# A change to a kernel

A Trainium2 kernel in Tile. Each change is traced through the code before it is run; then its result is given, and at the end why.

## The inputs

From the reference program:

~~~python
D_MODEL = 1024
BATCH = 1
SEQ = 1024
DEPTH = 1
HEAD_DIM = 64
CONV_CH = 256
CONV_WIDTH = 31
N_Q_HEADS = 12
N_KV_HEADS = 4
Q_PER_KV = N_Q_HEADS // N_KV_HEADS
NSA_WIDTH = N_Q_HEADS * HEAD_DIM
MIX_WIDTH = CONV_CH + NSA_WIDTH
KV_WIDTH = N_KV_HEADS * HEAD_DIM
CMP_LEN = 32
CMP_STRIDE = 16
CMP_HIDDEN = 256
SEL_BLOCK = 64
SEL_TOPK = 8
WINDOW = 512
Q_BLOCK = 64
N_BRANCH = 3
FORCED_BONUS = 1000.0
D_FF = -(-8 * D_MODEL // (3 * 256)) * 256
IN_COLS = 2 * CONV_CH + NSA_WIDTH + 6 * KV_WIDTH + N_BRANCH * N_Q_HEADS
EPS = 1e-6
kernel_name = "hymba_conformer_nsa_alibi_trunk"
_drawn_inputs = setup_inputs
def setup_inputs(seed: int = 0) -> dict:
    key = jax.random.key(seed)
    ks = jax.random.split(key, 20)
    f32 = jnp.float32
    def nrm(k, shape, scale):
        return jax.random.normal(k, shape, f32) * scale
    return {
        "x": nrm(ks[0], (BATCH, SEQ, D_MODEL), 1.0),
        "attn_norm": 1.0 + nrm(ks[1], (DEPTH, D_MODEL), 0.05),
        "w_in": nrm(ks[2], (DEPTH, D_MODEL, IN_COLS), D_MODEL ** -0.5),
        "conv_w": nrm(ks[3], (DEPTH, CONV_WIDTH, CONV_CH), CONV_WIDTH ** -0.5),
        "conv_b": nrm(ks[4], (DEPTH, CONV_CH), 0.01),
        "conv_ln_g": 1.0 + nrm(ks[5], (DEPTH, CONV_CH), 0.05),
        "conv_ln_b": nrm(ks[6], (DEPTH, CONV_CH), 0.01),
        "cmp_k_pe": nrm(ks[7], (DEPTH, CMP_LEN, HEAD_DIM), 0.1),
        "cmp_k_w1": nrm(ks[8], (DEPTH, CMP_LEN, HEAD_DIM, CMP_HIDDEN), (CMP_LEN * HEAD_DIM) ** -0.5),
        "cmp_k_w2": nrm(ks[9], (DEPTH, CMP_HIDDEN, HEAD_DIM), CMP_HIDDEN ** -0.5),
        "cmp_v_pe": nrm(ks[10], (DEPTH, CMP_LEN, HEAD_DIM), 0.1),
        "cmp_v_w1": nrm(ks[11], (DEPTH, CMP_LEN, HEAD_DIM, CMP_HIDDEN), (CMP_LEN * HEAD_DIM) ** -0.5),
        "cmp_v_w2": nrm(ks[12], (DEPTH, CMP_HIDDEN, HEAD_DIM), CMP_HIDDEN ** -0.5),
        "w_out": nrm(ks[13], (DEPTH, MIX_WIDTH, D_MODEL), MIX_WIDTH ** -0.5),
        "ffn_norm": 1.0 + nrm(ks[14], (DEPTH, D_MODEL), 0.05),
        "w_gate_up": nrm(ks[15], (DEPTH, D_MODEL, 2 * D_FF), D_MODEL ** -0.5),
        "w_down": nrm(ks[16], (DEPTH, D_FF, D_MODEL), D_FF ** -0.5),
        "final_norm": 1.0 + nrm(ks[17], (D_MODEL,), 0.05),
    }
def setup_inputs(seed=0):
    import zlib
    import numpy as np
    out = dict(_drawn_inputs(seed))
    spreads = {}
    factors = {'conv_b': 8.0,
     'conv_ln_g': 2.922,
     'conv_ln_b': 21.595,
     'cmp_k_pe': 38.743,
     'cmp_v_pe': 2.899}
    for name, (base, spread) in spreads.items():
        noise = np.random.default_rng([zlib.crc32(name.encode()), seed]).standard_normal(out[name].shape)
        drawn = base * np.exp(spread * noise) if base else spread * noise
        out[name] = jnp.asarray(drawn.astype(out[name].dtype))
    for name, factor in factors.items():
        out[name] = (out[name] * factor).astype(out[name].dtype)
    return out
~~~

## The kernel

This version passes the check below. Parts that the changes do not touch are left out, as marked.

~~~python
import itertools
import math
from contextlib import ExitStack, contextmanager
import numpy as np
import concourse.bass as bass
import concourse.tile as tile
from concourse import mybir
from concourse.masks import make_identity
from concourse._compat import with_exitstack
F32 = mybir.dt.float32
F32R = mybir.dt.float32r
AF = mybir.ActivationFunctionType
ALU = mybir.AluOpType
AX = mybir.AxisListType
PSUM = bass.MemoryType.PSUM
P = 128
T = 1024
DM = 1024
NT = T // P
KT = DM // P
CONV = 256
WIDTH = 31
HEADS = 12
GROUPS = 4
REP = HEADS // GROUPS
HD = 64
DFF = 2816
NF = DFF // P
EPS = 1e-6
SCALE = HD ** -0.5
BIG = 2.0 ** 96
BIG_C = 2.0 ** 104
CLAMP = 2.0 ** 90
FORCED = 1000.0
NEG = -1.0e30
C_Q = 2 * CONV
C_KC = C_Q + HEADS * HD
C_VC = C_KC + 256
C_KS = C_VC + 256
C_VS = C_KS + 256
C_KW = C_VS + 256
C_VW = C_KW + 256
C_G = C_VW + 256
WCH = 1096
def _slopes(n):
    def pow2(m):
        start = 2.0 ** (-8.0 / m)
        return [start ** (i + 1) for i in range(m)]
    c = 2 ** math.floor(math.log2(n))
    s = pow2(n) if c == n else pow2(c) + pow2(2 * c)[0::2][: n - c]
    return [float(v) for v in np.asarray(s, dtype=np.float32)]
SLOPES = _slopes(HEADS)
RATIO_B = 0.82
RATIO_C = 1.6
RATIO_D = 1.3
LEAD_C = 8.0
LEAD_D = -20.0
FIRST_B = 48
CMP_AT = (5, 8, 11, 14, 17, 20, 23, 25)
CMP_LAT = 3
CMP_PRE = 2
LEAD = 5.0
MIXLAT = 6.0
CMP_LAT2 = 2
TICK = 5.0
SLOW0 = 36
PACE_B = 4
ACCS = "zs"
# ... lines 69 to 71 left out
PACE_C = 0
CONV_LAG = 5.0
STAGE_GAPS = 5.0, 0.7, 10.0, 0.0
PIECES = 4
@with_exitstack
def tile_hymba(ctx: ExitStack, tc, x, attn_norm, w_in, conv_w, conv_b, conv_ln_g, conv_ln_b,
               cmp_k_pe, cmp_k_w1, cmp_k_w2, cmp_v_pe, cmp_v_w1, cmp_v_w2,
               w_out, ffn_norm, w_gate_up, w_down, final_norm, out):
    nc = tc.nc
    dve, act, pool, pe, sp = nc.vector, nc.scalar, nc.gpsimd, nc.tensor, nc.sync
    def open_pool(name, side):
        stack = ExitStack()
        return stack, stack.enter_context(tc.tile_pool(name=name, bufs=1, side=side, reuse_waits="tile"))
    cp = ctx.enter_context(tc.tile_pool(name="const", bufs=1, side="left"))
    wp = ctx.enter_context(tc.tile_pool(name="weights", bufs=3, side="left"))
    ps = ctx.enter_context(tc.tile_pool(name="psum", bufs=4, space=PSUM))
    BANKS = {"s": 2, "t": 3, "o": 1, "z": 2}
    ALL = "".join(c for k in range(3) for c in "stoz" if k < BANKS[c] and c != "z") + "zz"
    def bank(name, tag="z"):
        return ps.tile([P, 512], F32, tag=tag, name=name, bufs=BANKS[tag])
# ... lines 92 to 98 left out
    bias_d = tc.dram_tile([GROUPS, 16, 512], F32, name="bias_d")
    pc_d = tc.dram_tile([GROUPS, 4, P, 2 * REP * P], F32, name="pc_d")
    ident = cp.tile([P, P], F32, name="ident")
    make_identity(nc, ident)
    mhalf = cp.tile([P, 1], F32, name="mhalf")
    dve.memset(mhalf, -0.5)
    qsc = cp.tile([P, HEADS // 2], F32, name="qsc")
    for h in range(HEADS):
        pool.memset(qsc[(h % 2) * HD:(h % 2 + 1) * HD, h // 2:h // 2 + 1], -SCALE / SLOPES[h])
    slo = cp.tile([P, HEADS], F32, name="slo")
    for h in range(HEADS):
        pool.memset(slo[:, h:h + 1], SLOPES[h])
    gates = cp.tile([P, NT, 36], F32, name="gates")
    kc = cp.tile([P, GROUPS, 2, 64], F32R, name="kc")
    vcs = cp.tile([P, GROUPS, 2, HD], F32R, name="vcs")
    base = cp.tile([P, T + 384], F32, name="base")
    MM = 0.216
    def run(gen):
        for _ in gen:
            pass
    phase = [0, 0]
    lastpe = [None]
    def mm(*args, **kw):
        lastpe[0] = pe.matmul(*args, **kw)
    class Drive:
        def __init__(self):
            self.t, self.sides = 0.0, []
        def side(self, gen, at=0.0):
            self.sides.append([max(self.t, at), gen])
        def step(self, s):
            with tc.issue_after(lastpe[0].ins):
                d = next(s[1], None)
            if d is None:
                self.sides.remove(s)
            else:
                s[0] = self.t + d
        def run(self, main):
            for d in main:
                self.t += d
                for s in list(self.sides):
                    if s[0] <= self.t:
                        self.step(s)
        def rest(self):
            while self.sides:
                self.step(self.sides[0])
    def weave(main, fill, ratio, lead=0.0, slow=iter(())):
        due, tick = -lead, 0.0
        for d in main:
            due += d * (ratio[phase[0]] if isinstance(ratio, tuple) else ratio)
            while due > 0:
                d2 = next(fill, None)
                if d2 is None:
                    break
                if d2 < 0:
# ... lines 153 to 155 left out
            if ("conv", "in") in done and phase[1] >= SLOW0:
                tick += d
                while tick > TICK:
                    tick -= TICK
                    next(slow, None)
    class Feed:
        def __init__(self, loads, depth=3):
            self.loads, self.out, self.n, self.depth = loads, [], 0, depth
        def ahead(self, upto):
            while len(self.out) < min(upto, len(self.loads)):
                self.out.append(self.loads[len(self.out)]())
        def get(self, held=0):
            self.n += 1
            self.ahead(self.n - held + self.depth - 1)
            return self.out[self.n - 1]
    turn = [0, ACCS]
    def acc_bank(name):
        turn[0] += 1
        return bank(name, turn[1][turn[0] % len(turn[1])])
    pace = []
    def load_w(parts, a, b, eng=pool):
        raw = wp.tile([P, WCH], F32, tag="raw", name="w_raw", bufs=2)
        hi = wp.tile([P, WCH], F32R, tag="whi", name="w_hi")
        lo = wp.tile([P, WCH], F32R, tag="wlo", name="w_lo")
# ... lines 180 to 184 left out
        for c, src in parts:
            sp.dma_start(v[:, :, c:c + src.shape[-1]], src.rearrange("(k p) c -> p k c", p=P))
        act.copy(hi[:, :n], raw[:, :n])
        step = n // PIECES if eng is pool else n
        for c in range(0, n, step):
# ... lines 190 to 192 left out
    def split(hi, lo, src):
        return act.copy(hi, src), dve.tensor_sub(lo, src, hi.bitcast(F32))
    def norm_rows(dst, src, grow, p, tmp):
        ss = p.tile([P, 1], F32, tag="ss", name="ss", bufs=4)
        act.activation(tmp, src, AF.Square, accum_out=ss)
        rs = p.tile([P, 1], F32, tag="rs", name="rs", bufs=4)
        dve.tensor_scalar(rs, ss, 1.0 / DM, EPS, op0=ALU.mult, op1=ALU.add)
        pool.tensor_tensor(rs, rs, mhalf, op=ALU.pow)
        dve.scalar_tensor_tensor(dst, src, rs, grow, op0=ALU.mult, op1=ALU.mult)
        return rs
    def transpose_tile(src, hhi, hlo, col, tag="t"):
        for jj in range(2):
            b = bank("tp", tag)
            for k in range(4):
                pe.transpose(b[:, k * P:(k + 1) * P], src[:, (jj * 4 + k) * P:(jj * 4 + k + 1) * P], ident)
            b3 = b.rearrange("p (k t) -> p k t", k=4)
            done = split(hhi[jj][:, :, col:col + P], hlo[jj][:, :, col:col + P], b3)
        return done
    py_stack, py = open_pool("conv", "left")
    pm_stack, pm = open_pool("pm", "left")
    p1_stack, p1 = open_pool("p1", "left")
    p2_stack, p2 = open_pool("p2", "left")
    pa_stack, pa = open_pool("pa", "right")
    def a4(name):
        return pa.tile([P, DM], F32, tag="a4", name=name, bufs=3)
    def t3(shape, dt, name, bufs=3):
        return p1.tile(shape, dt, tag=name, name=name, bufs=bufs)
    def quarters(h, w):
        if h:
            return [pm.tile([P, 4, 512], F32R, tag=("act", "x1")[w], name="h1", bufs=2) for _ in range(2)]
        return [pa.tile([P, 4, 512], F32R, name=f"h0_{w}_{j}") for j in range(2)]
    hhi = [quarters(h, 0) for h in range(2)]
    hlo = [quarters(h, 1) for h in range(2)]
    def win_chunk(c0):
        return load_w([(0, w_in[0, :, c0:c0 + P])], KT, P)
    def value_loads(c0, g0, eng=pool):
        return [lambda kh=kh: load_w([(0, w_in[0, kh * 512:(kh + 1) * 512, c0:c0 + 256]),
                                      (256, w_in[0, kh * 512:(kh + 1) * 512, C_G + g0:C_G + g0 + 18])], 4, 274, eng)
                for kh in range(2)]
    def value_tile(ws, g0, dst, t):
# ... lines 233 to 242 left out
        vv = p1.tile([P, GROUPS, 2, HD], F32R, tag="vv", name="vv", bufs=2)
# ... lines 244 to 246 left out
    def value_gates(g0, hf):
        gt = gates[:, hf * 4:hf * 4 + 4, g0:g0 + 18]
        act.activation(gt, gt, AF.Exp, scale=-1.0)
        dve.tensor_scalar(gt, gt, 1.0, None, op0=ALU.add)
        dve.reciprocal(gt, gt)
    def values(feed, g0, dst, hf):
        ws = [feed.get(), feed.get(1)]
        for t in range(hf * 4, hf * 4 + 4):
            yield from value_tile(ws, g0, dst, t)
        value_gates(g0, hf)
    xts, head = [], []
    for t in range(6):
        if t < 4:
            if t % 2 == 0:
                x2 = pa.tile([P, 2, DM], F32, tag="xc", name="xt", bufs=2)
            xts.append(x2[:, t % 2, :])
        else:
            xts.append(p2.tile([P, DM], F32, tag="xt", name="xt", bufs=2))
# ... lines 265 to 273 left out
    for t in range(4):
# ... lines 275 to 277 left out
        if t == 1:
            x2 = pa.tile([P, 2, DM], F32, tag="xc", name="xt", bufs=2)
# ... lines 280 to 284 left out
    def late_rows():
        for t in range(4, 8):
            with tc.issue_after(rows_in[0].ins), tc.issue_after(rows_in[1].ins):
                late[:] = [norm_rows(xts[t], xts[t], grow, pa, a4("junk"))]
            yield 4.0
            transpose_tile(xts[t], hhi[1], hlo[1], (t % 4) * P)
# ... lines 291 to 300 left out
    cols = py.tile([P, P], F32, name="cols")
    dve.tensor_copy(cols, rt[:, :P])
    for c0, c1 in ((0, 2 * WIDTH), (2 * WIDTH + 2, 2 * WIDTH + 6)):
        dve.tensor_scalar(cols[:, c0:c1], rt[:, c0:c1], 0.5, None, op0=ALU.mult)
    cb = p1.tile([P, NT, 64], F32, name="cb")
    ft = p1.tile([P, NT, 16], F32, name="ft")
    def tables(late, gap):
# ... lines 308 to 310 left out
        yield gap
        pool.tensor_scalar(cb, cb, -15.5, None, op0=ALU.add)
        pool.affine_select(cb, cb, pattern=[[P, NT], [-16, 64]], compare_op=ALU.is_ge, fill=BIG_C,
                           base=-31, channel_multiplier=1)
# ... lines 315 to 344 left out
    def gemm_t(o, wh, wl, hf):
        n = 0
        for k in range(KT):
            for a, b in ((wh, hhi), (wl, hhi), (wh, hlo)):
                mm(o, a[:, k, :], b[hf][k // 4][:, k % 4, :], start=n == 0, stop=n == 3 * KT - 1)
                n += 1
                yield MM
    def project_d(feed, dst, row, halves, scaled=False):
        wh, wl = feed.get()
        for hf in halves:
            o = acc_bank("zo")
            yield from gemm_t(o, wh, wl, hf)
            zh = p1.tile([P, 512], F32R, tag="zh", name="zh", bufs=2)
            zl = p1.tile([P, 512], F32R, tag="zl", name="zl", bufs=2)
            if scaled:
                sc = qsc[:, row // P:row // P + 1]
                act.mul(zh, o, sc)
                dve.scalar_tensor_tensor(zl, o, sc, zh.bitcast(F32), op0=ALU.mult, op1=ALU.subtract)
            else:
                split(zh, zl, o)
            for i, z in ((0, zh), (1, zl)):
                sp.dma_start(dst[i, row:row + P, hf * 512:(hf + 1) * 512], z.bitcast(F32))
    def compress_in(feed, pe_col, out):
        ws = [feed.get(), feed.get(1)]
        xh = pa.tile([P, 8, GROUPS, 68], F32R, tag="xc", name="xh", bufs=2)
        xl = pa.tile([P, 8, GROUPS, 68], F32R, tag="xc", name="xl", bufs=2)
        for X in (xh, xl):
# ... lines 372 to 374 left out
        for hf in range(2):
            for m in range(2):
# ... lines 377 to 379 left out
                for g2 in range(2):
                    for l2 in range(2):
                        src = o[g2 * 64:(g2 + 1) * 64, :].rearrange("p (c j l) -> p j c l", j=8, l=2)[:, :, :, l2]
                        sl = slice(l2 * 64, (l2 + 1) * 64)
                        dh = xh[sl, :, m * 2 + g2, hf * 32:hf * 32 + 32]
                        dl = xl[sl, :, m * 2 + g2, hf * 32:hf * 32 + 32]
                        split(dh, dl, src)
        out.extend((xh, xl))
    def silu(u, th):
        act.activation(th, u, AF.Tanh)
        dve.scalar_tensor_tensor(u, th, 1.0, u, op0=ALU.add, op1=ALU.mult)
    def compress(xh, xl, feed, w2, tag, out):
        hs = [bank("h0", tag), bank("h1", tag)]
        n = 0
        for jc in range(4):
            wh, wl = feed.get()
            if jc == 1:
                w2r = pa.tile([P, 2, HD], F32, tag="w2r", name="w2r")
# ... lines 398 to 406 left out
        ah = pa.tile([P, 2, 256], F32R, tag="ah", name="ah")
        al = pa.tile([P, 2, 256], F32R, tag="al", name="al")
        for ht in range(2):
            bc = pa.tile([P, 1], F32, tag="bc", name="bc", bufs=2)
            dve.tensor_scalar(bc, hs[ht][:, 64:65], 0.5, None, op0=ALU.mult)
            af, th = [pa.tile([P, 256], F32, tag="af", name="af", bufs=2) for _ in range(2)]
            dve.tensor_scalar(af.rearrange("p (g n) -> p g n", g=GROUPS),
                              hs[ht][:, :264].rearrange("p (g n) -> p g n", g=GROUPS)[:, :, 0:64],
                              0.5, bc, op0=ALU.mult, op1=ALU.add)
            silu(af, th)
            split(ah[:, ht, :], al[:, ht, :], af)
        sp.dma_start(w2r, w2[0].rearrange("(t p) d -> p t d", p=P))
        w2h = pa.tile([P, 2, P], F32R, tag="w2h", name="w2h")
        w2l = pa.tile([P, 2, P], F32R, tag="w2l", name="w2l")
# ... lines 421 to 423 left out
    def compress_k(ah, al, w2h, w2l):
        o = bank("kc", "o")
        n = 0
        for ht in range(2):
            for a, b in ((w2h, ah), (w2l, ah), (w2h, al)):
                pe.matmul(o[:, :256], a[:, ht, :], b[:, ht, :], start=n == 0, stop=n == 5)
                n += 1
        split(kc[:, :, 0, :], kc[:, :, 1, :], o[:, :256].rearrange("p (g n) -> p g n", g=GROUPS))
    def compress_v(ah, al, w2h, w2l):
        o = bank("vc", "o")
        dup = pa.tile([P, 2, 2, GROUPS, 2, 64], F32R, tag="xc", name="dup", bufs=2)
# ... lines 435 to 447 left out
    tail = py.tile([P, 2, 30], F32, name="tail")
    pool.memset(tail, 0.0)
    def conv_loads():
        return [lambda c=c: win_chunk(c) for ct in range(2) for c in (CONV + ct * P, ct * P)]
    def conv_in(feed, hf, wide=False):
        y = py.tile([P, 2, 30 + 512], F32, tag="y", name="y")
        pool.tensor_copy(y[:, :, 0:30], tail)
        for ct in range(2):
# ... lines 456 to 460 left out
            sg = p1.tile([P, 512], F32, tag="zh", name="sg", bufs=2)
            act.activation(sg, os[0], AF.Tanh, scale=0.5)
            dve.scalar_tensor_tensor(y[:, ct, 30:], sg, 1.0, os[1], op0=ALU.add, op1=ALU.mult)
        if hf == 0:
            pool.tensor_copy(tail, y[:, :, 512:])
        ys[hf] = y
    ys = {}
    def conv_taps(hf):
        y = ys[hf]
        accs = [py.tile([P, 512], F32, tag="cacc", name="cacc", bufs=2) for _ in range(2)]
        for ct in range(2):
            ac = accs[ct]
            dve.tensor_scalar(ac, y[:, ct, 0:512], cols[:, ct:ct + 1], cols[:, 62 + ct:63 + ct], op0=ALU.mult,
                              op1=ALU.add)
            yield 0.0
            for w0 in range(1, WIDTH, 2):
                c2 = cols[:, 2 * w0 + ct:2 * w0 + ct + 3]
                if pace:
                    c2 = py.tile([P, 3], F32, tag="c2", name="c2", bufs=4)
                    pool.tensor_copy(c2, pace[-1])
                    pool.tensor_copy(c2, cols[:, 2 * w0 + ct:2 * w0 + ct + 3])
                for w in range(w0, w0 + 2):
                    c = 2 * (w - w0)
                    dve.scalar_tensor_tensor(ac, y[:, ct, w:w + 512], c2[:, c:c + 1], ac, op0=ALU.mult, op1=ALU.add)
                yield 0.0
        for _ in range(3):
            yield 0.0
        conv_accs[hf] = accs
    conv_accs = {}
    def conv_tail(hf):
        accs = conv_accs[hf]
        for q4 in range(4):
            t = hf * 4 + q4
            b = bank("cl", "t")
            for ct in range(2):
                pe.transpose(b[:, ct * P:(ct + 1) * P], accs[ct][:, q4 * P:(q4 + 1) * P], ident)
            st = py.tile([P, 6], F32, tag="st", name="st", bufs=2)
            dve.bn_stats(st, b[:, :256])
            mv = py.tile([P, 2], F32, tag="mv", name="mv", bufs=2)
            dve.bn_aggr(mv, st)
            rs = py.tile([P, 1], F32, tag="crs", name="crs", bufs=2)
            dve.tensor_scalar(rs, mv[:, 1:2], EPS, None, op0=ALU.add)
            pool.tensor_tensor(rs, rs, mhalf, op=ALU.pow)
            cn = py.tile([P, 256], F32, tag="cn", name="cn", bufs=2)
            dve.tensor_scalar(cn, b[:, :256], mv[:, 0:1], rs, op0=ALU.subtract, op1=ALU.mult)
            for _ in range(2):
                yield 0.0
            yield CONV_LAG
            b = bank("cm", "t")
            for ct in range(2):
                pe.transpose(b[:, ct * P:(ct + 1) * P], cn[:, ct * P:(ct + 1) * P], ident)
            cf, th = [py.tile([P, 2, P], F32, tag="cn", name="cf", bufs=2) for _ in range(2)]
            for ct in range(2):
                dve.tensor_scalar(cf[:, ct, :], b[:, ct * P:(ct + 1) * P], cols[:, 64 + ct:65 + ct],
                                  cols[:, 66 + ct:67 + ct], op0=ALU.mult, op1=ALU.add)
            silu(cf, th)
            m2 = [py.tile([P, 2, P], F32R, tag=f"m{i}", name="m2") for i in range(2)]
            split(m2[0], m2[1], cf)
            for i in range(2):
                sp.dma_start(mix_d[i, 0:256, t * P:(t + 1) * P].rearrange("(c p) t -> p c t", p=P), m2[i].bitcast(F32))
            yield 0.0
        done.add(("conv", hf))
    done = set()
    def cmp_stage(g, qt):
        i0 = qt * 2
        qc = t3([P, REP, 256], F32R, "qc", 1)
        for w in range(2):
            sp.dma_start(qc[w * 64:(w + 1) * 64].bitcast(F32),
                         q_d[w, g * 192:(g + 1) * 192, i0 * P:(i0 + 2) * P].rearrange("(r d) t -> d r t", d=HD))
        s = t3([P, 6, 64], F32, "cs", 2)
        s4 = s.rearrange("p (i r) n -> p i r n", r=REP)
        yield 0.0
        for il in range(2):
            sb = bank("sc", "s")
            for r in range(REP):
                pe.matmul(sb[:, r * P:(r + 1) * P], qc[:, r, il * P:(il + 1) * P], kc[:, g], start=True, stop=True)
            sb4 = sb[:, :384].rearrange("p (r c n) -> p r c n", r=REP, c=2)
            dve.tensor_tensor(s4[:, il], sb4[:, :, 0, :], cb[:, i0 + il, :].unsqueeze(1).to_broadcast([P, REP, 64]),
                              op=ALU.add)
            dve.tensor_tensor(s4[:, il], s4[:, il], sb4[:, :, 1, :], op=ALU.add)
        yield 0.7
        m = p1.tile([P, 6], F32, tag="cm", name="cm", bufs=3)
        dve.tensor_reduce(m, s, axis=AX.X, op=ALU.min)
        dve.tensor_scalar(m, m, CLAMP, None, op0=ALU.min)
        bm = p1.tile([P, 6], F32, tag="bm", name="bm", bufs=3)
        dve.tensor_tensor(bm.rearrange("p (i r) -> p i r", r=REP), m.rearrange("p (i r) -> p i r", r=REP),
                          slo[:, g * REP:(g + 1) * REP].unsqueeze(1).to_broadcast([P, 2, REP]), op=ALU.mult)
        l = p1.tile([P, 6], F32, tag="cl", name="cl", bufs=3)
        for u in range(6):
            act.activation(s[:, u, :], s[:, u, :], AF.Exp, scale=-SLOPES[g * REP + u % REP], bias=bm[:, u:u + 1],
                           accum_out=l[:, u:u + 1])
        dve.tensor_scalar(l, l, 1e-30, None, op0=ALU.max)
        dve.reciprocal(l, l)
        pool.tensor_tensor(s, s, l.unsqueeze(2).to_broadcast([P, 6, 64]), op=ALU.mult)
        pg = t3([P, 6, 64], F32, "pg", 2)
        gt = gates[:, i0:i0 + 2, g * 9:(g + 1) * 9].rearrange("p i (r b) -> p i r b", b=3)[:, :, :, 0]
        pool.tensor_tensor(pg.rearrange("p (i r) n -> p i r n", r=REP), s4,
                           gt.unsqueeze(3).to_broadcast([P, 2, REP, 64]), op=ALU.mult)
        yield None
        pct = t3([P, 3, 2, P], F32R, "pct", 2)
        pt = bank("pt", "t")
        for v in range(3):
            pe.transpose(pt[:, v * P:(v + 1) * P], pg[:, 2 * v:2 * v + 2, :], ident)
        yield 0.33
        pt3 = pt[:, :384].rearrange("p (v q) -> p v q", q=P)
        for e in range(2):
            src = pt3[e * 64:(e + 1) * 64]
            act.copy(pct[0:64, :, e, :], src)
            dve.tensor_sub(pct[64:128, :, e, :], src, pct[0:64, :, e, :].bitcast(F32))
        sp.dma_start(pc_d[g, qt], pct.bitcast(F32).rearrange("p v e q -> p (v e q)"))
        done.add(("pc", g, qt))
        if qt < 2:
            return
        im = p1.tile([P, 2, 64], F32, tag="im", name="im", bufs=2)
        pool.tensor_tensor(im, s4[:, :, 0, :], s4[:, :, 1, :], op=ALU.add)
        pool.tensor_tensor(im, im, s4[:, :, 2, :], op=ALU.add)
        ib = p1.tile([P, 2, 16], F32, tag="ib", name="ib", bufs=2)
        im4 = im.rearrange("p i (j n) -> p i j n", n=4)
        dve.tensor_reduce(ib, im4, axis=AX.X, op=ALU.add)
        dve.tensor_tensor(ib[:, :, 1:16], ib[:, :, 1:16], im4[:, :, 0:15, 3], op=ALU.add)
        dve.tensor_tensor(ib, ib, ft[:, i0:i0 + 2, :], op=ALU.add)
        us = p1.tile([P, 2, 16], F32, tag="us", name="us", bufs=4)
        for il in range(2):
            mx = p1.tile([P, 8], F32, tag="mx", name="mx", bufs=2)
            dve.max(mx, ib[:, il, :])
            dve.match_replace(us[:, il, :], mx, ib[:, il, :], 4.0 * NEG)
        dve.tensor_tensor(us, us, ib, op=ALU.is_equal)
        chosen[g].append(us)
        if qt == 3:
            yield None
            ut = bank("ut", "t")
            for v in range(4):
                pe.transpose(ut[0:16, v * P:(v + 1) * P], chosen[g][v // 2][:, v % 2, :], ident)
            bt = p1.tile([16, 512], F32, tag="bt", name="bt")
            yield 0.43
            dve.tensor_scalar(bt, ut[0:16, :], BIG, None, op0=ALU.mult)
            sp.dma_start(bias_d[g], bt)
            done.add(("bias", g))
    chosen = [[] for _ in range(GROUPS)]
    def attention(p, bufs, extra, ratio):
        parts = ((0, 1, 2, 3), (4, 5, 6, 7))
        steps = [(part, g, i, br) for part in range(2) for g in range(GROUPS) for i in parts[part] for br in (1, 0)]
        kt, vt, q2s, pcts, prs, accs, both = {}, {}, {}, {}, {}, {}, {}
        def size(st):
            i = st[2]
            return i + 1 if st[3] == 0 else min(i + 1, 5)
        def load_pair(g, i):
            q2 = p.tile([P, REP, 2 * P], F32R, tag="q", name="q2", bufs=bufs["q"])
            for w in range(2):
                sp.dma_start(q2[w * 64:(w + 1) * 64].bitcast(F32),
                             q_d[w, g * 192:(g + 1) * 192, i * P:(i + 2) * P].rearrange("(r d) t -> d r t", d=HD))
            for j in range(2):
                q2s[g, i + j] = [[q2[:, r, j * P:(j + 1) * P]] * 2 for r in range(REP)]
        def load(st):
            part, g, i, br = st
            hf = i // 4
            ns = parts[part][-1] + 1
            if i == parts[part][0]:
                assert not hf or (("kv", g // 2) in done and ("v", g // 2) in done)
                src = (ks_d, kw_d)[br]
                kk = p.tile([P, 2, T], F32R, tag=f"k{br}", name="kt", bufs=bufs["k"])[:, :, :ns * P]
                kf = kk.bitcast(F32)
                sl = src[:, g * 64:(g + 1) * 64, :ns * P].rearrange("w d t -> d w t")
                sp.dma_start(kf[0:64], sl)
                if br == 1 or not hf:
                    sp.dma_start(kf[64:128], sl)
                else:
                    sp.dma_start(kf[64:128, 0, :], sl[:, 0, :])
                    sp.dma_start(kf[64:80, 1, :], hot_d)
                kt[part, g, br] = kk
                vv = p.tile([P, NT, P], F32R, tag=f"v{br}", name="vt", bufs=bufs["v"])[:, :ns, :]
                sp.dma_start(vv.bitcast(F32), (vs_d, vw_d)[br][:ns * P, g, :].rearrange("(k p) d -> p k d", p=P))
                vt[part, g, br] = vv
            if br == 1 and not hf:
                if g == 0 and i == 0:
                    load_pair(g, 0)
                elif i == 1:
                    load_pair(g, 2)
                elif i == 3 and g + 1 < GROUPS:
                    load_pair(g + 1, 0)
            elif br == 1:
                cols_i = slice(i * P, (i + 1) * P)
                q2 = p.tile([P, 2, REP, P], F32R, tag="q", name="q2", bufs=bufs["q"])
                qf = q2.bitcast(F32)
                qs = [q_d[w, g * 192:(g + 1) * 192, cols_i].rearrange("(r d) t -> d r t", d=HD) for w in range(2)]
                sp.dma_start(qf[0:64, 0], qs[0])
                sp.dma_start(qf[64:128, 0], qs[1])
                sp.dma_start(qf[0:64, 1], qs[0])
                assert ("bias", g) in done
                il = i - 4
                sp.dma_start(qf[64:80, 1], bias_d[g, :, il * P:(il + 1) * P].unsqueeze(1).to_broadcast([16, REP, P]))
                q2s[g, i] = [[q2[:, w, r, :] for w in range(2)] for r in range(REP)]
        def load_pct(st):
            part, g, i, br = st
            assert ("pc", g, i // 2) in done
            pct = p.tile([P, REP * P], F32R, tag="pct2", name="pct", bufs=2)
            sp.dma_start(pct.bitcast(F32), pc_d[g, i // 2, :, (i % 2) * REP * P:(i % 2 + 1) * REP * P])
            pcts[g, i] = pct
        def scores(st, r):
            part, g, i, br = st
            hf = i // 4
            if r == 0:
                load(st)
            nk = size(st)
            k0 = i + 1 - nk
            n = nk * P
            cut = {5: 384, 7: 384}.get(nk, 512)
            edges = [0, n] if n <= 512 else [0, cut, n]
            if r == 0:
                prs[st] = [p.tile([P, REP], F32, tag="l3", name="l3", bufs=26)]
            l3 = prs[st][0]
            q2, kk_ = q2s[g, i][r], kt[part, g, br]
            if hf:
                pr = p.tile([P, T], F32, tag="pr", name="pr", bufs=bufs["pr"])
            else:
                if br == 1:
                    both[g, i, r] = p.tile([P, T], F32, tag="pr", name="pr", bufs=bufs["pr"])
                pr = both[g, i, r][:, (1 - br) * 512:(2 - br) * 512]
            m = 3.0e38
            dur = 0.0
            for a, e in zip(edges, edges[1:]):
                s = bank("s", "s")
                sv = s[:, :e - a]
                kk = slice(k0 * P + a, k0 * P + e)
                pe.matmul(sv, q2[0], kk_[:, 0, kk], start=True, stop=False)
                if br == 0 and hf:
                    pe.matmul(sv, q2[1][0:80], kk_[0:80, 1, kk], start=False, stop=True)
                else:
                    pe.matmul(sv, q2[0], kk_[:, 1, kk], start=False, stop=True)
                dur += 2 * max(0.107, (e - a) / 2400.0)
                mn = p.tile([P, 1], F32, tag="m", name="m", bufs=16)
                t0 = T if br and nk == 5 and a == 0 else T - n + a
                dve.tensor_tensor_reduce(pr[:, a:e], sv, base[:, t0:t0 + e - a], SLOPES[g * REP + r], m,
                                         ALU.add, ALU.min, mn)
                m = mn
            act.activation(pr[:, :n], pr[:, :n], AF.Exp, bias=m, scale=-1.0, accum_out=l3[:, r:r + 1])
            prs[st].append(pr)
            if r == REP - 1:
                pace.append(l3)
                dve.tensor_scalar(l3, l3, 1e-30, None, op0=ALU.max)
                dve.reciprocal(l3, l3)
                for r2 in range(REP):
                    x_ = prs[st][1 + r2][:, :n]
                    c = g * 9 + r2 * 3 + 1 + br
                    pool.tensor_scalar(x_, x_, l3[:, r2:r2 + 1], gates[:, i, c:c + 1], op0=ALU.mult, op1=ALU.mult)
            return dur
        def transposed(st, kk):
            pt = bank("pt", "t")
            for r in range(REP):
                pe.transpose(pt[:, r * P:(r + 1) * P], prs[st][1 + r][:, kk * P:(kk + 1) * P], ident)
            ph = p.tile([P, REP * P], F32R, tag="ph", name="ph", bufs=bufs["ph"])
            pl = p.tile([P, REP * P], F32R, tag="pl", name="pl", bufs=bufs["ph"])
            split(ph, pl, pt[:, :384])
            return ph, pl
        def product(st, kk, ph, pl):
            part, g, i, br = st
            nk = size(st)
            dur = 0.32
            if br == 1 and kk == 0:
                accs[g, i] = bank("o", "o")
                pe.matmul(accs[g, i][:, :384], vcs[:, g], pcts[g, i], start=True, stop=False)
                dur += 0.16
            o = accs[g, i]
            v = vt[part, g, br][:, i + 1 - nk + kk, :]
            last = br == 0 and kk == nk - 1
            pe.matmul(o[:, :384], v, ph, start=False, stop=False)
            pe.matmul(o[:, :384], v, pl, start=False, stop=last)
            if last:
                ou = p.tile([P, 384], F32, tag="ou", name="ou")
                act.copy(ou[64:128, :], o[64:128, :384])
                dve.tensor_tensor(ou[0:64, :], o[0:64, :384], ou[64:128, :], op=ALU.add)
                oh = p.tile([P, 384], F32R, tag="oh", name="oh")
                act.copy(oh[0:64, :], ou[0:64, :])
                pool.tensor_sub(oh[64:128, :], ou[0:64, :], oh[0:64, :].bitcast(F32))
                r0 = CONV + g * 192
                done.add(("mix", g, i))
                for w in range(2):
                    sp.dma_start(mix_d[w, r0:r0 + 192, i * P:(i + 1) * P].rearrange("(r d) t -> d r t", d=HD),
                                 oh[w * 64:(w + 1) * 64, :].bitcast(F32).rearrange("d (r t) -> d r t", r=REP))
            return dur
        LAG = 2
        room = bufs["pr"] // REP
        def fits(n, want):
            used = sum(1 if st[2] >= 4 else 0.5 for st in steps[max(n, 0):want + 1])
            return math.ceil(used) <= room
        cost = [size(st) * 0.97 * (1 + ratio[st[0]]) for st in steps]
        asked = 0
        pend = []
        for n in range(-1, len(steps)):
            phase[:] = [steps[max(n, 0)][0], n]
            want, ahead = n + 2, 0.0
            while want < len(steps) and fits(n, want) and ahead < LEAD:
                ahead += cost[want - 1]
                want += 1
            want = min(want, len(steps))
            todo = [(st, r) for st in steps[asked:want] for r in range(REP)]
            asked = max(asked, want)
            if n < 0:
                load_pct(steps[0])
            elif steps[n][3] and n + 2 < len(steps):
                load_pct(steps[n + 2])
            ts = range(size(steps[n])) if n >= 0 else []
            m = max(len(ts), 1)
            total, given = len(todo), 0
            for k in range(m):
# ... lines 766 to 781 left out
    def q_load(m):
        return lambda: win_chunk(C_Q + m * P)
    def kv_loads():
        return [lambda c=c, m=m: win_chunk(c + m * P) for m in range(2) for c in (C_KW, C_KS)]
    def kv_project(feed, hf):
        for m in range(2):
            for dst in (kw_d, ks_d):
                yield from project_d(feed, dst, m * P, (hf,))
    def stages_in(g):
        for qt in range(2):
            gaps = iter(STAGE_GAPS)
            for _ in cmp_stage(g, qt):
                yield next(gaps)
    def taps_in(n):
        taps = conv_taps(0)
        for _ in taps:
            yield n
    def in_turn(main, others, part):
        others = iter(others)
        for n, d in enumerate(main):
            yield d
            if n % part == part - 1:
                yield from next(others, ())
        for o in others:
            yield from o
    def w1_loads(w1):
        w1f = w1[0].rearrange("l d h -> (l d) h")
        return [lambda jc=jc: load_w([(0, w1f[jc * 512:(jc + 1) * 512, :])], 4, 256) for jc in range(4)]
    def mixed_in(a, b):
        return [ld for pair in itertools.zip_longest(a, b) for ld in pair if ld]
# ... lines 812 to 871 left out
    def ask(k, s):
        def go():
            while k and k not in done:
                next(fill)
            return next(s, None)
        return go
    def go_on(s):
        return lambda: next(s, None)
    def rest(s):
        def go():
            next(s, None)
            return sum(s, 0.0)
        return go
    stages = [(g, qt) for g in range(GROUPS) for qt in (2, 3)]
    extra = {}
    for (g, qt), at in zip(stages, CMP_AT):
        s = cmp_stage(g, qt)
        for dt, fn in ((-CMP_PRE, ask(("q", g) if qt > 1 else None, s)), (0, go_on(s)), (CMP_LAT, go_on(s)),
                       (CMP_LAT, go_on(s)), (CMP_LAT + CMP_LAT2, rest(s))):
            extra.setdefault(at + dt, []).append(fn)
    SETS = ((0, 1, 2, 3), (4, 5, 6, 7))
    x1s, h2, pools, acts = {}, {}, {}, {}
    def out_loads():
        return [lambda kq=kq, ch=ch, c=c: load_w(
            [(0, w_out[0, (kq * 4 + 2 * c) * P:(kq * 4 + 2 * c + 2) * P, ch * 512:(ch + 1) * 512])], 2, 512)
            for kq in range(2) for ch in range(2) for c in range(2)]
    def out_loads_k(p):
        def load(kt, ch):
            raw = p.tile([P, 512], F32, tag="oraw", name="o_raw")
            hi = p.tile([P, 512], F32R, tag="ohi", name="o_hi", bufs=2)
            lo = p.tile([P, 512], F32R, tag="olo", name="o_lo", bufs=2)
            sp.dma_start(raw, w_out[0, kt * P:(kt + 1) * P, ch * 512:(ch + 1) * 512])
            act.copy(hi, raw)
            for c in (0, 256):
                q = slice(c, c + 256)
                pool.tensor_sub(lo[:, q], raw[:, q], hi[:, q].bitcast(F32))
            return hi, lo
        return [lambda kt=kq * 4 + k, ch=ch: load(kt, ch) for kq in range(2) for ch in range(2) for k in range(4)]
    def ffn_loads(fp):
        return ([lambda c=c: load_w([(0, w_gate_up[0, :, c:c + P])], KT, P)
                 for f in (2 * fp, 2 * fp + 1) for c in (f * P, DFF + f * P)]
                + [lambda f=f: load_w([(0, w_down[0, f * P:(f + 1) * P, :])], 1, DM) for f in (2 * fp, 2 * fp + 1)])
    def set_in(si, p):
        acts[si] = p
        pairs = [p.tile([P, 2, DM], F32, tag="x1", name="x1", bufs=2) for _ in range(2)]
        x1s[si] = [pairs[j // 2][:, j % 2, :] for j in range(4)]
    def x_in(si, ch):
        h = slice(ch * 512, (ch + 1) * 512)
        for t, x1 in zip(SETS[si], x1s[si]):
            sp.dma_start(x1[:, h], x[0, t * P:(t + 1) * P, h])
    def set_norm(si, p):
        pools[si] = p
        h2[si] = [[p.tile([P, 4, 512], F32R, tag=f"h2{w}", name="h2", bufs=2) for _ in range(2)] for w in range(2)]
    def mixed(si, kq):
        return ("conv", si) in done and all(("mix", g, i) in done for g in range((2, GROUPS)[kq]) for i in SETS[si])
    def mix_in(si, kq, p, tag="act", tokens=True):
        assert mixed(si, kq)
        t0, n = SETS[si][0] * P, len(SETS[si]) * P
        mix = [p.tile([P, 4, n], F32R, tag=tag, name="mix", bufs=2) for _ in range(2)]
        src = [mix_d[w, kq * 512:(kq + 1) * 512, t0:t0 + n].rearrange("(k p) t -> p k t", p=P) for w in range(2)]
        for a, b in ((0, 1), (1, 2), (2, 4)):
            for w in range(2):
                if tokens:
                    sp.dma_start(mix[w][:, :, a * P:b * P].bitcast(F32), src[w][:, :, a * P:b * P])
                else:
                    sp.dma_start(mix[w][:, a:b, :].bitcast(F32), src[w][:, a:b, :])
        return mix
# ... lines 939 to 971 left out
    def load_row(row, vec):
        sp.dma_start(row, vec.partition_broadcast(P))
    def norm_space(p):
        a, b = [p.tile([P, 2, DM], F32, tag="act", name="rows", bufs=2) for _ in range(2)]
        return a[:, 0, :], (a[:, 1, :], b[:, 0, :], b[:, 1, :])
    def ffn_norm_in(si, tag):
        grow, xns = norm_space(acts[si])
        load_row(grow, ffn_norm[0])
        for t, x1 in enumerate(x1s[si]):
            xn = xns[t % 3]
            norm_rows(xn, x1, grow, pools[si], xn)
            yield 4.0
            transpose_tile(xn, h2[si][0], h2[si][1], t * P, tag)
            yield 0.9
    banks, splits = [0], []
    def next_bank(name, tags):
        banks[0] += 1
        return bank(name, tags[banks[0] % len(tags)])
    def act_split(aw, f2, af):
        splits[:] = split(aw[:, 0, f2, :], aw[:, 1, f2, :], af)
    def up_part(feed, sets, tags, aws):
        for f2 in range(2):
# ... lines 994 to 1006 left out
            for si in sets:
                af = pools[si].tile([P, 512], F32, tag="af", name="af", bufs=1 + si)
                act.activation(af, gu[si][0], AF.Silu)
                dve.tensor_tensor(af, gu[si][1], af, op=ALU.mult)
                act_split(aws[si], f2, af)
    def down_part(wd, sets, tags, aws, end=False):
# ... lines 1013 to 1028 left out
    def down_lead(wd, si, aws):
        def product(o, k, t, ch):
            wh, wl = wd[k]
            for n, (a, b) in enumerate(((0, wh), (0, wl), (1, wh))):
                pe.matmul(o, aws[si][:, a, k, t * P:(t + 1) * P], b[:, 0, ch * 512:(ch + 1) * 512],
                          start=k == 0 and n == 0, stop=k == 1 and n == 2)
                yield MM
        sums = [(t, ch) for t in range(len(x1s[si])) for ch in range(2)]
        for group in (sums[:6], sums[6:7], sums[7:]):
            os = [next_bank("dn", ALL) for _ in group]
            for k in range(2):
# ... lines 1040 to 1044 left out
    def new_aws(sets):
        return {si: acts[si].tile([P, 2, 2, 512], F32R, tag="act", name="aw", bufs=2) for si in sets}
    def ffn(feed, sets, tags):
        aws = new_aws(sets)
        yield from up_part(feed, sets, tags, aws)
        yield 3.0
        wd = [feed.get(), feed.get(1)]
        yield from down_part(wd, sets, tags, aws)
    def half(si, w, kh, th):
        return h2[si][w][kh][:, :, th * 256:(th + 1) * 256]
    def wino_terms(si, p, tmp):
        def val(w, kh, th):
            return half(si, w, kh, th).bitcast(F32)
        x, y = (tmp[:, i, :].rearrange("p (k t) -> p k t", k=4) for i in range(2))
        def term(src):
            h, l = [p.tile([P, 4, 256], F32R, tag="term", name="term", bufs=8) for _ in range(2)]
            split(h, l, src)
            return h, l
        def less(dst, src, kh, th):
            dve.tensor_sub(dst, src, val(0, kh, th))
            dve.tensor_sub(dst, dst, val(1, kh, th))
        def from_(dst, kh, th, src):
            dve.tensor_sub(dst, val(0, kh, th), src)
            dve.tensor_tensor(dst, dst, val(1, kh, th), op=ALU.add)
# ... lines 1069 to 1079 left out
    def cut(p, src, tag, n):
        h, l = [p.tile([P, src.shape[1], P], F32R, tag=tag + w, name="w_" + tag, bufs=n) for w in ("h", "l")]
        splits[:] = act.copy(h, src), dve.tensor_sub(l, src, h.bitcast(F32))
        return h, l
    def wino_raw(f, g, u):
        for r, c in ((g, f * P), (u, DFF + f * P)):
            sp.dma_start(r, w_gate_up[0, :, c:c + P].rearrange("(k p) c -> p k c", p=P))
        return g, u
    def wino_sums(raw, uraw, q):
        a11, a12, a21, a22 = raw[:, 0:4, :], raw[:, 4:8, :], uraw[:, 0:4, :], uraw[:, 4:8, :]
        def total(tag, op, a, b):
            s = q.tile([P, 4, P], F32, tag=tag, name="sum", bufs=2)
            dve.tensor_tensor(s, a, b, op=op)
            return s
        s1 = total("ohi", ALU.add, a21, a22)
        yield s1
        s2 = total("olo", ALU.subtract, s1, a11)
        yield s2
        yield total("ohi", ALU.subtract, a11, a21)
        yield total("olo", ALU.subtract, a12, s2)
    def wino_load(f, p, q, raws=None, sums=None):
        if raws is None:
            raw = wp.tile([P, WCH], F32, tag="raw", name="g_raw", bufs=2)[:, :KT * P]
            raws = wino_raw(f, raw.rearrange("p (k c) -> p k c", k=KT),
                            (p, last["p"])[f % 2 == 0].tile([P, KT, P], F32, tag="uraw", name="u_raw"))
# ... lines 1105 to 1107 left out
        w = []
        for s in sums or wino_sums(raw, uraw, q):
            w.append(cut(p, s, "s", 6))
        w1, w2, w3, w4 = w
# ... lines 1112 to 1114 left out
    def some(gen, n):
        for _ in range(n):
            if next(gen, None) is None:
                return
    def wino_up(ws, terms, aw, f2, down, p, tags, between):
        y, z, a = [next_bank(n, tags)[:, :256] for n in ("yy", "zz", "aa")]
        c22 = p.tile([P, 256], F32, tag="c", name="c22", bufs=2)
        def product(m, o, fresh):
            wh, wl = ws[m]
            hh, hl = terms[m]
            n = 0
            for k in range(4):
                for w, h in ((wh, hh), (wl, hh), (wh, hl)):
                    pe.matmul(o, w[:, k, :], h[:, k, :], start=fresh and n == 0, stop=n == 11,
                              skip_group_check=not fresh)
                    n += 1
        af = pd.tile([P, 512], F32, tag="af", name="af", bufs=2)
        product(0, y, True)
        act.copy(af[:, :256], y)
        product(1, z, True)
        act.copy(c22, z)
        some(down, between[0])
        product(2, y, False)
        act.copy(af[:, 256:], y)
        product(3, a, True)
        dve.tensor_tensor(af[:, :256], a, af[:, :256], op=ALU.add)
# ... lines 1141 to 1144 left out
        dve.tensor_tensor(af[:, 256:], z, af[:, 256:], op=ALU.add)
        act.activation(af, af, AF.Silu)
        some(down, between[2])
        product(6, y, False)
        dve.tensor_tensor(af[:, :256], y, af[:, :256], op=ALU.mult)
        dve.tensor_tensor(af[:, 256:], c22, af[:, 256:], op=ALU.mult)
        act_split(aw, f2, af)
        some(down, 6)
    @contextmanager
    def issue_after(those):
        with ExitStack() as stack:
            for that in those:
                stack.enter_context(tc.issue_after(that.ins))
            yield
    def wino_ffn(fps, p, terms, ahead, down, behind):
        loads = [lambda f=2 * fp + f2: wino_load(f, p, pd) for fp in fps for f2 in range(2)][1:]
        def down_load(f, own):
            if own:
                return load_w([(0, w_down[0, f * P:(f + 1) * P, :])], 1, DM, dve)
            raw = wp.tile([P, WCH], F32, tag="raw", name="d_raw", bufs=2)[:, :DM]
            sp.dma_start(raw, w_down[0, f * P:(f + 1) * P, :])
            return [x.rearrange("p (o k) c -> p o (k c)", o=1)
                    for x in cut(p, raw.rearrange("p (k c) -> p k c", c=P), "g", 2)]
# ... lines 1168 to 1181 left out
    def norm_out(si, t, ch):
        if "grow" not in last:
            last["grow"] = last["p"].tile([P, DM], F32, tag="term", name="grow", bufs=8)
# ... lines 1185 to 1187 left out
        if ch == 0:
            last["xn"] = p.tile([P, DM], F32, tag="term", name="xo", bufs=8)
            last["sq"] = p.tile([P, DM], F32, tag="term", name="sq", bufs=8) if end else last["xn"]
            last["ss"] = [p.tile([P, 1], F32, tag="fs", name="fs", bufs=8) for _ in range(2)]
        xn, ss = last["xn"], last["ss"]
        sq = act.activation(last["sq"][:, half], x1[:, half], AF.Square, accum_out=ss[ch])
        if tt == NT - 1 and ch == 1:
            with tc.issue_after(sq.ins):
                for t0, h, x0, r0 in last["late"]:
                    act.mul(x0[:, h], x0[:, h], r0)
                    sp.dma_start(out[0, t0 * P:(t0 + 1) * P, h], x0[:, h])
        if end:
            dve.tensor_tensor(xn[:, half], x1[:, half], grow[:, half], op=ALU.mult)
        if ch == 0:
            dve.tensor_scalar(ss[0], ss[0], 1.0 / DM, EPS, op0=ALU.mult, op1=ALU.add)
            return
        rs = p.tile([P, 1], F32, tag="rs", name="rs", bufs=4)
        dve.scalar_tensor_tensor(rs, ss[1], 1.0 / DM, ss[0], op0=ALU.mult, op1=ALU.add)
        pool.tensor_tensor(rs, rs, mhalf, op=ALU.pow)
        for c in range(2):
# ... lines 1208 to 1211 left out
            if end and c == 0:
                act.mul(xn[:, h], xn[:, h], rs)
            elif end:
                dve.tensor_scalar(xn[:, h], xn[:, h], rs, None, op0=ALU.mult)
            elif c == 0:
                act.mul(xn[:, h], x1[:, h], rs)
                pool.tensor_mul(xn[:, h], xn[:, h], grow[:, h])
            else:
                dve.scalar_tensor_tensor(xn[:, h], x1[:, h], rs, grow[:, h], op0=ALU.mult, op1=ALU.mult)
            sp.dma_start(out[0, tt * P:(tt + 1) * P, h], xn[:, h])
    last = {"late": []}
    feed = Feed(out_loads() + [ld for fp in range(NF // 2) for ld in ffn_loads(fp)])
    FT = ["z"]
# ... lines 1225 to 1247 left out
    def second(p):
        set_in(1, p)
        set_norm(1, p)
        yield from out_proj_k(Feed(out_loads_k(p), 2), 1, ALL[:6])
        yield from ffn_norm_in(1, "t")
    BUFS = dict(k=1, v=1, q=2, pr=9, ph=3)
    def conv_rest():
        yield from conv_taps(1)
        yield from conv_tail(1)
# ... lines 1257 to 1268 left out
    tmp = acts[1].tile([P, 2, DM], F32, tag="act", name="terms", bufs=2)
    last["p3"].close()
    p5_stack, last["p"] = open_pool("p5", "right")
    raws = wino_raw(2, base[:, :KT * P].rearrange("p (k c) -> p k c", k=KT),
                    last["p"].tile([P, KT, P], F32, tag="uraw", name="u_raw"))
    terms = wino_terms(1, last["p"], tmp)
    sums = list(wino_sums(*raws, pd))
    two = acts[0].tile([P, 2, DM], F32, tag="act", name="rows", bufs=2)
    load_row(two[:, 0, :], final_norm)
# ... lines 1278 to 1288 left out
    with issue_after([gone] + splits):
        ahead = [wino_load(2, p4, pd, raws, sums)]
    wd = [feed.get(), feed.get(1)]
    with tc.manual_schedule(engines={mybir.EngineType.PE}):
# ... lines 1293 to 1298 left out
_INS = ['x', 'attn_norm', 'w_in', 'conv_w', 'conv_b', 'conv_ln_g', 'conv_ln_b',
        'cmp_k_pe', 'cmp_k_w1', 'cmp_k_w2', 'cmp_v_pe', 'cmp_v_w1', 'cmp_v_w2',
        'w_out', 'ffn_norm', 'w_gate_up', 'w_down', 'final_norm']
_OUTS = [((1, 1024, 1024), 'float32')]
def kernel(**inputs):
# ... lines 1304 to 1310 left out
    for name in _INS:
        a = _np.ascontiguousarray(inputs[name])
        arrays[f"in_{name}_dram"] = a
        args.append(nc.dram_tensor(f"in_{name}_dram", a.shape, _mybir.dt.from_np(a.dtype), kind="ExternalInput").ap())
    for i, (shape, dtype) in enumerate(_OUTS):
        dt = _mybir.dt.from_np(_np.dtype(dtype))
        args.append(nc.dram_tensor(f"out_{i}_dram", shape, dt, kind="ExternalOutput").ap())
# ... lines 1318 to 1323 left out
~~~

## The check

Each version is built for the chip and then run in the instruction-level simulator with its race detector on. The run must end, and the outputs must be finite and agree with the reference within bounds. A version can fail by a data race, a semaphore race, a deadlock, NaN or inf, wrong values, a read of memory that it has not written, or a refusal by the build. The simulator fills memory that was never written with NaN and refuses most reads of bytes that still belong to an earlier tile. Tile gives a tile its slot at its first write; tiles of one tag take their slots in the order in which the code first writes them, while other ready work may be reordered; a deadlock over slots is found when the kernel is built.

## Change 1, to the kernel above

~~~diff
--- before.py
+++ after.py
@@ -521,6 +521,13 @@
             yield 0.0
         done.add(("conv", hf))
     done = set()
+    def floored(p, n, bufs):
+        l2 = p.tile([P, n, 2], F32, tag="l2", name="l2", bufs=bufs)
+        pool.memset(l2[:, :, 1:2], 1e-30)
+        return l2
+    def floor_recip(l, l2):
+        dve.tensor_reduce(l, l2, axis=AX.X, op=ALU.max)
+        dve.reciprocal(l, l)
     def cmp_stage(g, qt):
         i0 = qt * 2
         qc = t3([P, REP, 256], F32R, "qc", 1)
@@ -541,16 +548,16 @@
         yield 0.7
         m = p1.tile([P, 6], F32, tag="cm", name="cm", bufs=3)
         dve.tensor_reduce(m, s, axis=AX.X, op=ALU.min)
-        dve.tensor_scalar(m, m, CLAMP, None, op0=ALU.min)
         bm = p1.tile([P, 6], F32, tag="bm", name="bm", bufs=3)
-        dve.tensor_tensor(bm.rearrange("p (i r) -> p i r", r=REP), m.rearrange("p (i r) -> p i r", r=REP),
-                          slo[:, g * REP:(g + 1) * REP].unsqueeze(1).to_broadcast([P, 2, REP]), op=ALU.mult)
+        dve.scalar_tensor_tensor(bm.rearrange("p (i r) -> p i r", r=REP), m.rearrange("p (i r) -> p i r", r=REP), CLAMP,
+                                 slo[:, g * REP:(g + 1) * REP].unsqueeze(1).to_broadcast([P, 2, REP]),
+                                 op0=ALU.min, op1=ALU.mult)
         l = p1.tile([P, 6], F32, tag="cl", name="cl", bufs=3)
+        l2 = floored(p1, 6, 3)
         for u in range(6):
             act.activation(s[:, u, :], s[:, u, :], AF.Exp, scale=-SLOPES[g * REP + u % REP], bias=bm[:, u:u + 1],
-                           accum_out=l[:, u:u + 1])
-        dve.tensor_scalar(l, l, 1e-30, None, op0=ALU.max)
-        dve.reciprocal(l, l)
+                           accum_out=l2[:, u, 0:1])
+        floor_recip(l, l2)
         pool.tensor_tensor(s, s, l.unsqueeze(2).to_broadcast([P, 6, 64]), op=ALU.mult)
         pg = t3([P, 6, 64], F32, "pg", 2)
         gt = gates[:, i0:i0 + 2, g * 9:(g + 1) * 9].rearrange("p i (r b) -> p i r b", b=3)[:, :, :, 0]
@@ -600,7 +607,7 @@
     def attention(p, bufs, extra, ratio):
         parts = ((0, 1, 2, 3), (4, 5, 6, 7))
         steps = [(part, g, i, br) for part in range(2) for g in range(GROUPS) for i in parts[part] for br in (1, 0)]
-        kt, vt, q2s, pcts, prs, accs, both = {}, {}, {}, {}, {}, {}, {}
+        kt, vt, q2s, pcts, prs, accs, both, sums = {}, {}, {}, {}, {}, {}, {}, {}
         def size(st):
             i = st[2]
             return i + 1 if st[3] == 0 else min(i + 1, 5)
@@ -668,7 +675,8 @@
             edges = [0, n] if n <= 512 else [0, cut, n]
             if r == 0:
                 prs[st] = [p.tile([P, REP], F32, tag="l3", name="l3", bufs=26)]
-            l3 = prs[st][0]
+                sums[st] = floored(p, REP, 6)
+            l3, l2 = prs[st][0], sums[st]
             q2, kk_ = q2s[g, i][r], kt[part, g, br]
             if hf:
                 pr = p.tile([P, T], F32, tag="pr", name="pr", bufs=bufs["pr"])
@@ -693,12 +701,11 @@
                 dve.tensor_tensor_reduce(pr[:, a:e], sv, base[:, t0:t0 + e - a], SLOPES[g * REP + r], m,
                                          ALU.add, ALU.min, mn)
                 m = mn
-            act.activation(pr[:, :n], pr[:, :n], AF.Exp, bias=m, scale=-1.0, accum_out=l3[:, r:r + 1])
+            act.activation(pr[:, :n], pr[:, :n], AF.Exp, bias=m, scale=-1.0, accum_out=l2[:, r, 0:1])
             prs[st].append(pr)
             if r == REP - 1:
                 pace.append(l3)
-                dve.tensor_scalar(l3, l3, 1e-30, None, op0=ALU.max)
-                dve.reciprocal(l3, l3)
+                floor_recip(l3, l2)
                 for r2 in range(REP):
                     x_ = prs[st][1 + r2][:, :n]
                     c = g * 9 + r2 * 3 + 1 + br
~~~

### Trace

1. The diff, hunk by hunk.
- Hunk 1 adds `floored(p, n, bufs)`: a `[P, n, 2]` F32 tile under tag "l2", with column 1 set to 1e-30 by `pool.memset`. It also adds `floor_recip(l, l2)`: a DVE max-reduce over the last axis into `l`, then a reciprocal in place.
- Hunk 2 (`cmp_stage`) drops the clamp of `m` and folds `min CLAMP` and `mult slo` into one `dve.scalar_tensor_tensor` writing `bm`. The exponent sums go to `l2[:, u, 0:1]`, and `floor_recip(l, l2)` replaces max and reciprocal.
- Hunk 3 adds the dict `sums` in `attention`.
- Hunk 4 (`scores`) allocates `sums[st] = floored(p, REP, 6)` at r == 0, and sets `l3, l2`.
- Hunk 5 sends the sums to `l2[:, r, 0:1]` and calls `floor_recip(l3, l2)` at r == 2.

2. Does the fused clamp compute the same `bm`? Before: `m = min(m, CLAMP)`, then `bm = m * slo`. After: `(m min CLAMP) * slo` with in0 = m viewed `[P, 2, 3]`, scalar CLAMP = 2^90 and in1 = slo broadcast `[P, 2, 3]`. Order of operands is (out, in0, scalar, in1, op0, op1), as in `dve.scalar_tensor_tensor(dst, src, rs, grow, op0=ALU.mult, op1=ALU.mult)`. 2^90 is exact in fp32, so values match bit for bit. `m` has no other reader in `cmp_stage`: only `bm` is used later, as `bias=bm[:, u:u + 1]`. Both SBUF inputs span all 128 partitions from partition 0, the same quadrant. An immediate scalar also occurs in `dve.scalar_tensor_tensor(u, th, 1.0, u, ...)`. The values agree.

3. Is every byte of `l2` written before `floor_recip` reads it? In `cmp_stage`, n = 6: the memset covers `l2[:, 0..5, 1]`, and the activations u = 0, 1, ..., 5 write `l2[:, u, 0]`. That is 12 of 12 elements per partition. In `scores`, n = REP = 3: the memset covers column 1 of three rows, and r = 0, 1, 2 write column 0, with `floor_recip` issued at r == 2 after the third activation. All 6 elements are written. Memset and activation touch different words, and the reduce depends on both through Tile's tracking of each tile. No unwritten read remains.

4. Does the max-reduce give `max(sum, 1e-30)`? `l2` is `[P, n, 2]`, reduced along `AX.X`, the innermost axis, to `[P, n]`; `l` is `[P, 6]` and `l3` is `[P, 3]`. The same form occurs as `dve.tensor_reduce(ib, im4, axis=AX.X, op=ALU.add)`, a 4-D input into a 3-D output. Reduction with max is an ordinary comparison, and the sum is at least 0, so the result equals the old one. 1e-30 is a normal fp32 number. The low-precision concern does not arise, since all is F32.

5. Is `accum_out=l2[:, u, 0:1]` legal? It is `[P, 1]` in SBUF; the start is u*8 bytes into the tile, 4-byte aligned. The earlier target was `l[:, u:u + 1]`, also `[P, 1]`. An accumulator output that overwrites is required: the former `l` was never zeroed before its activation either, and the values were right, so the write replaces old contents. The same holds for column 0 of `l2`. The memset through Pool has a strided destination of 8-byte step; the target is SBUF, which GpSimd may write.

6. `l` and `l3` now get their first write later. `l` (tag "cl", bufs 3) used to be first written by the activation; now by the reduce. `l3` (tag "l3", bufs 26) likewise moves from r == 0's activation to the reduce at r == 2. Slots go in first-write order, which is the order of the code. Can `pace.append(l3)` put an unwritten tile in reach? The append is just before `floor_recip(l3, l2)` in the same Python call, with no yield or call between. `pool.tensor_copy(c2, pace[-1])` in `conv_taps` runs only when a generator is advanced, after `scores` has returned. So at that point `l3` has been written in code order. Its shape is `[P, 3]` and `c2` is `[P, 3]`: unchanged.

7. Does the pace read hit a tile already released? `pace[-1]` is the newest `l3` appended; its tag has 26 slots, and its allocation rate per step is unchanged. At the time of a read, later `l3` tiles may have been declared but not written, as steps are taken in order `(st, r)`; the slot is taken at first write, and those writes come in step order. A read in code order precedes the reuse 26 steps later. Before the change, the r == 0 activation took the slot; now it is taken later, so the holding time only shrinks. That closes.

8. Can the "l2" rotation deadlock or be released too early? In `scores`, `sums[st]` lives from r == 0 to r == 2. `todo = [(st, r) for st in steps[asked:want] for r in range(REP)]` completes one step's r = 0, 1, 2 before the next begins. So at most one `l2` is open in code order; slot 7's memset waits for the release of the first, whose last reader is the reduce of step 1, already issued. With 6 slots no reader comes after a needed successor. Lines 766 to 781, which dispatch `todo`, are left out; the list order is the printed part.

9. In `cmp_stage`, the tile is opened and read between `yield 0.7` and `yield None`, with no yield in between. Interleaved generators cannot leave one open. Three slots are ample.

10. Is tag "l2" used with clashing meaning in one pool? `cmp_stage` uses `p1`; `attention` uses its argument `p`, whose call is in unseen lines. If `p` were `p1`, the tag would carry bufs 3 in one place and 6 in another, and sizes 48 and 24 bytes. Printed evidence: `attention` uses tags "m", "pr", "q", "l3", "pct2", while `p1` has "cm", "qc", "mx", and `cmp_stage` runs inside attention as `extra`. The tags "m" and "ph" are not shared with printed `p1` tags. `p2` is opened for "xt" and seems the natural room, but the call is not printed. The verdict does not rest on an unseen line.

11. Does the Pool memset cause an ordering cycle? Pool works in order: the memset for step n+6 waits on the reduce of step n, on DVE. That reduce waits on the activations of step n, which wait on DVE's score reduces and on matmuls into bank "s". Pool's work before it in code order, the `pool.tensor_scalar(x_, ...)` of step n+5, itself waits on a later reciprocal. So the memset adds no wait that Pool has not already passed. Scheduler reordering could raise the memset early, but it waits only on older work.

12. Space: p1 gains one tag of 3 slots and p one of 6 slots, tens of bytes each before padding. `SBUF padded to 32×128B` states a padding that, if 32 bytes per partition, makes 3*64 + 6*32 = 384 bytes. The total depends on left-out tiles and cannot be formed. The growth is small against the pools listed.

13. DVE hazards: `tensor_reduce` writes `l`, then `reciprocal` reads it on the same engine. The Trainium skill's VectorE page warns that the drain alone does not make such a read safe; Tile tracks the dependence and emits the wait. `reduce(m)` then `scalar_tensor_tensor` is the same case. The `l2` read by DVE of Pool and ACT output is likewise tracked per tile.

14. Weighing. Values are identical, all new bytes are written first, and slot lifetimes are short. The riskiest access is the max-reduce of `l2`, closed by `pool.memset(l2[:, :, 1:2], 1e-30)` together with the three or six `accum_out` writes. What remains is small space growth in an unseen total. The forecast is a pass.

Verdict before the run: it passes the check (chance of passing: 86 in 100).

### Result

The version passed the check. It also gave the right result on a Trainium2 chip.

## Why change 1 passed

A near version produced NaN or inf:

~~~text
NonfiniteError: cl_1496 has 93 nonfinite elements, 12.109375%
~~~

From that version to this one:

~~~diff
--- before.py
+++ after.py
@@ -522,4 +522,11 @@
         done.add(("conv", hf))
     done = set()
+    def floored(p, n, bufs):
+        l2 = p.tile([P, n, 2], F32, tag="l2", name="l2", bufs=bufs)
+        pool.memset(l2[:, :, 1:2], 1e-30)
+        return l2
+    def floor_recip(l, l2):
+        dve.tensor_reduce(l, l2, axis=AX.X, op=ALU.max)
+        dve.reciprocal(l, l)
     def cmp_stage(g, qt):
         i0 = qt * 2
@@ -547,9 +554,9 @@
                                  op0=ALU.min, op1=ALU.mult)
         l = p1.tile([P, 6], F32, tag="cl", name="cl", bufs=3)
+        l2 = floored(p1, 6, 3)
         for u in range(6):
             act.activation(s[:, u, :], s[:, u, :], AF.Exp, scale=-SLOPES[g * REP + u % REP], bias=bm[:, u:u + 1],
-                           accum_out=l[:, u:u + 1])
-        dve.reciprocal(l, l)
-        pool.tensor_scalar(l, l, 1e30, None, op0=ALU.min)
+                           accum_out=l2[:, u, 0:1])
+        floor_recip(l, l2)
         pool.tensor_tensor(s, s, l.unsqueeze(2).to_broadcast([P, 6, 64]), op=ALU.mult)
         pg = t3([P, 6, 64], F32, "pg", 2)
@@ -601,5 +608,5 @@
         parts = ((0, 1, 2, 3), (4, 5, 6, 7))
         steps = [(part, g, i, br) for part in range(2) for g in range(GROUPS) for i in parts[part] for br in (1, 0)]
-        kt, vt, q2s, pcts, prs, accs, both = {}, {}, {}, {}, {}, {}, {}
+        kt, vt, q2s, pcts, prs, accs, both, sums = {}, {}, {}, {}, {}, {}, {}, {}
         def size(st):
             i = st[2]
@@ -669,5 +676,6 @@
             if r == 0:
                 prs[st] = [p.tile([P, REP], F32, tag="l3", name="l3", bufs=26)]
-            l3 = prs[st][0]
+                sums[st] = floored(p, REP, 6)
+            l3, l2 = prs[st][0], sums[st]
             q2, kk_ = q2s[g, i][r], kt[part, g, br]
             if hf:
@@ -694,10 +702,9 @@
                                          ALU.add, ALU.min, mn)
                 m = mn
-            act.activation(pr[:, :n], pr[:, :n], AF.Exp, bias=m, scale=-1.0, accum_out=l3[:, r:r + 1])
+            act.activation(pr[:, :n], pr[:, :n], AF.Exp, bias=m, scale=-1.0, accum_out=l2[:, r, 0:1])
             prs[st].append(pr)
             if r == REP - 1:
                 pace.append(l3)
-                dve.reciprocal(l3, l3)
-                pool.tensor_scalar(l3, l3, 1e30, None, op0=ALU.min)
+                floor_recip(l3, l2)
                 for r2 in range(REP):
                     x_ = prs[st][1 + r2][:, :n]
~~~

The place that could break most easily is the softmax denominator of a row with no visible block. There `m` is huge, `CLAMP` bounds it, and every exponential can underflow, so the accumulated sum is 0. In the passing version the sum goes to `l2[:, u, 0:1]`, beside a floor written by `pool.memset(l2[:, :, 1:2], 1e-30)`. `dve.tensor_reduce(l, l2, axis=AX.X, op=ALU.max)` therefore hands `dve.reciprocal(l, l)` at least 1e-30, and the result stays at or below about 1e30, finite.

The near version ran `dve.reciprocal(l, l)` on the raw sum and only then `pool.tensor_scalar(l, l, 1e30, None, op0=ALU.min)`. The message names a `cl` tile, which is `l` in `cmp_stage`: 93 nonfinite elements, 12.109375%, and 93 of 768 (128 × 6) is exactly that share. 93 = 31 × 3: the mask's `base=-31` leaves tokens 0 to 30 without a block, in `REP` = 3 heads of the first query tile. The later `min` would likely have made the infinity finite, but the check refuses a nonfinite value on the way.

The deciding rule, floor before reciprocal, comes from the message and the code.

The trace in hindsight. Steps 3 and 4 decide it: all of `l2` is written first, and the max gives the old floored sum. The trace did not say that the sum really reaches 0 for 31 tokens; it only said it "is at least 0".

Step 8 is false in "slot 7's memset waits for the release of the first, whose last reader is the reduce of step 1, already issued" only in that there are 6 slots; the seventh tile is meant, and the conclusion stands.

Steps 10 and 12 rested on left-out lines (the pool given to `attention`, the space total), and step 8 partly on the left-out dispatch of `todo`. The pass settles those for the build and simulator, and the chip result was also right.

To carry over. When a guard on a softmax sum is moved or merged, check that the floor still acts before the reciprocal, since a clamp after it leaves an infinity in a tile that the check inspects.
